# A change to a kernel

A Trainium2 kernel in Tile. Each change is traced through the code before it is run; then its result is given, and at the end why.

## The inputs

From the reference program:

~~~python
D_MODEL = 1024
BATCH = 1
SEQ = 256
DEPTH = 2
POOL_WINDOWS = (2, 4, 8, 16)
POOL_GROUP = 64
POOL_WIDTH = POOL_GROUP * len(POOL_WINDOWS)
ATTN_HEADS = 4
ATTN_HEAD_DIM = 64
ATTN_WIDTH = ATTN_HEADS * ATTN_HEAD_DIM
IDX_HEADS = 8
IDX_DIM = 64
TOPK_MAX = 256
Q_BLOCK = 128
HGRN_HEADS = 4
HGRN_EXPAND = 128
HGRN_HEAD_V = 128
HGRN_KW = HGRN_HEADS * HGRN_EXPAND
HGRN_VW = HGRN_HEADS * HGRN_HEAD_V
HGRN_CHUNK = 64
KEY_MAX = 1.0 - 1e-6
REL_BUCKETS = 32
REL_MAX_DIST = 128
D_FF = 2816
N_SUB = 3
DN_ALPHA = (2 * DEPTH) ** 0.25
DN_BETA = (8 * DEPTH) ** -0.25
LN_EPS = 1e-5
RMS_EPS = 1e-6
MIX_WIDTH = POOL_WIDTH + ATTN_WIDTH + HGRN_VW
MIX_IN_WIDTHS = (POOL_WIDTH, ATTN_WIDTH, ATTN_WIDTH, ATTN_WIDTH, IDX_HEADS * IDX_DIM, IDX_DIM, IDX_HEADS,
                 HGRN_KW, HGRN_KW, HGRN_VW, HGRN_VW, 3 * D_MODEL)
MIX_IN_WIDTH = sum(MIX_IN_WIDTHS)
MIX_SPLITS = tuple(int(s) for s in np.cumsum(MIX_IN_WIDTHS)[:-1])
GRID_W = 64
CTX_LEN = 256
N_ODD = DEPTH // 2
def setup_inputs(seed=0):
    out = dict(first_inputs(seed))
    for name, value in second_inputs(seed + 1).items():
        if name != "x":
            out[name + "_2"] = value
    return out
def setup_inputs(seed=0):
    import zlib
    import numpy as np
    out = dict(_drawn_inputs(seed))
    spreads = {}
    factors = {'b_ada': 4.404,
     'pool_scale': 8.0,
     'hgrn_lb': 8.0,
     'hgrn_norm_g': 8.0,
     'norm_ffn_g_2': 3.151,
     'ffn_conv_b_2': 7.749,
     'gla_ab_2': 8.0,
     'ml_conv_b_2': 8.0,
     'gla_norm_g_2': 7.296,
     'ml_norm_g_2': 4.635,
     'ssd_conv_b_2': 7.152,
     'ssd_d_2': 8.0,
     'ssd_norm_g_2': 3.626}
    for name, (base, spread) in spreads.items():
        noise = np.random.default_rng([zlib.crc32(name.encode()), seed]).standard_normal(out[name].shape)
        drawn = base * np.exp(spread * noise) if base else spread * noise
        out[name] = jnp.asarray(drawn.astype(out[name].dtype))
    for name, factor in factors.items():
        out[name] = (out[name] * factor).astype(out[name].dtype)
    return out
~~~

## The kernel

This version passes the check below. Parts that the changes do not touch are left out, as marked.

~~~python
import math
from contextlib import ExitStack
from itertools import chain, cycle, islice
import numpy as np
import concourse.bass as bass
import concourse.tile as tile
from concourse import mybir
from concourse._compat import with_exitstack
F32 = mybir.dt.float32
F32R = mybir.dt.float32r
U8 = mybir.dt.uint8
AF = mybir.ActivationFunctionType
OP = mybir.AluOpType
AX = mybir.AxisListType
T = 256
D = 1024
KT = 8
DFF = 2816
FT = DFF // 128
ALPHA = 4.0 ** 0.25
LEVELS = (2, 4, 8, 16, 32, 64, 128)
NEG = -3.0e38
# ... lines 23 to 29 stand in the diff
EVEN_OFF = dict(gq=0, gk=256, gv=512, gg=1024, mq=1536, mk=2048, mv=2560, mo=3072, mg=3584)
MIX_OFF = dict(a=0, q=256, k=512, v=768, qi=1024, ki=1536, wi=1600, hq=1608, hf=2120, hi=2632, hg=3144, gates=3656)
def _consts():
    u = np.arange(128)[:, None]
    t = np.arange(128)[None, :]
    f = lambda m: m.astype(np.float32)
    parts = dict(
        ident=f(u == t), flip=f(u + t == 127), off4=0.25 * f(u != t),
        cap=np.where(u >= t, 3.4e38, NEG).astype(np.float32),
        mneg_b=np.where(u >= t, 0.0, -BIG).astype(np.float32),
    )
    levf, levb, mf, mb = [], [], [], []
    for L in LEVELS:
        mt = (t // L) * L + L // 2
        right = t >= mt
        levf.append(f(np.where(right, (u >= mt) & (u <= t), (u > t) & (u < mt))))
        levb.append(f(np.where(right, (u >= mt) & (u < t), (u >= t) & (u < mt))))
        same = (u // L) == (t // L)
        s_left = u < (u // L) * L + L // 2
        tr = np.nonzero(right[0])[0]
        tl = np.nonzero(~right[0])[0]
# ... lines 51 to 53 left out
    masks = np.concatenate(mf + mb, axis=1)
    small = np.concatenate(list(parts.values()), axis=1)
    offs = {k: i * 128 for i, k in enumerate(parts)}
    both = dict(ones=np.ones((128, 128), np.float32), cf=f(u <= t), sf=f(u > t), cb=f(u >= t), sb=f(u < t))
    lev = np.concatenate(levf + levb + list(both.values()), axis=1)
    boffs = {k: 1792 + i * 128 for i, k in enumerate(both)}
    pool = []
    for w in WINDOWS:
        s, tt = u, t
        band0 = ((s <= tt) & (s > tt - w)) / np.minimum(tt + 1, w) - (s == tt)
# ... lines 64 to 66 left out
    pool = np.concatenate(pool, axis=1)
    dist = np.maximum(np.arange(384) - 127, 0)
    d32 = np.maximum(dist, 1).astype(np.float32)
    large = 16 + (np.log(d32 / np.float32(16)) / np.float32(np.log(8.0)) * np.float32(16)).astype(np.int32)
    bucket = np.where(dist < 16, dist, np.minimum(large, 31))
    onehot = f(np.arange(32)[:, None] == bucket[None, :])
    onehot = np.ascontiguousarray(onehot[:, ::-1])
    return small, offs, boffs, lev, masks, pool, onehot
_SMALL, _OFF, _BOFF, _LEV, _MASK, _POOL, _OH = _consts()
_CONSTS = {"c_small": _SMALL, "c_lev": _LEV, "c_mask": _MASK, "c_pool": _POOL, "c_oh": _OH}
_COLV = (
    ("c", 8), ("c_2", 8), ("c_ctx_2", 8), ("b_ada", 144), ("ln_g", 48), ("ln_b", 48), ("mod_b_2", 96),
# ... lines 79 to 95 left out
class _K:
    def __init__(self, ctx, tc, I, out, dbg=None):
        self.ctx, self.tc, self.nc, self.I, self.out, self.dbg = ctx, tc, tc.nc, I, out, dbg or {}
        en = ctx.enter_context
        self.cp = en(tc.tile_pool(name="consts", bufs=1))
        self.wraw = en(tc.tile_pool(name="wraw", bufs=3))
        self.wsp = en(tc.tile_pool(name="wsplit", bufs=3))
        self.st = en(tc.tile_pool(name="stream", bufs=1))
        self.pp = en(tc.tile_pool(name="psum", bufs=2, space=bass.MemoryType.PSUM))
        self.dram = en(tc.tile_pool(name="scratch", bufs=1, space=bass.MemoryType.DRAM))
# ... lines 106 to 113 stand in the diff
    def fill(self, units):
        self.credit += units
        while self.credit >= self.pace:
            self.credit -= self.pace
            next(self.filler, None)
    def run(self, gen):
        for _ in gen:
            pass
    def weave(self, *gens):
        gens = [[g, n, 0] for g, n in gens]
        while gens:
            x = min(gens, key=lambda x: (x[2] + 0.5) / x[1])
            x[2] += 1
            try:
                next(x[0])
# ... lines 129 to 132 left out
    def mm(self, out, lhsT, rhs, start=True, stop=True):
        self.nc.tensor.matmul(out, lhsT, rhs, start=start, stop=stop)
    def ps(self, shape, tag="mm"):
        return self.pp.tile(shape, F32, tag=tag, name=tag, bufs=dict(mm=2, acc=3, aux=2, gv=1)[tag])
    def tt(self, out, a, b, op, eng=None):
        (eng or self.nc.vector).tensor_tensor(out=out, in0=a, in1=b, op=op)
    def mul(self, out, a, b, eng=None):
        self.tt(out, a, b, OP.mult, eng)
    def add(self, out, a, b, eng=None):
        self.tt(out, a, b, OP.add, eng)
    def sub(self, out, a, b, eng=None):
        self.tt(out, a, b, OP.subtract, eng)
    def stt(self, out, a, s, b, op0, op1, **kw):
        self.nc.vector.scalar_tensor_tensor(out, a, s, b, op0=op0, op1=op1, **kw)
    def ts(self, out, a, s1, s2=None, op0=OP.mult, op1=OP.bypass, eng=None):
        if s2 is None:
            (eng or self.nc.vector).tensor_scalar(out, a, s1, None, op0=op0)
        else:
            (eng or self.nc.vector).tensor_scalar(out, a, s1, s2, op0=op0, op1=op1)
    def act(self, out, a, f=AF.Copy, **kw):
        self.nc.scalar.activation(out, a, f, **kw)
    def silu2(self, out, p, th):
        self.act(th, p, AF.Tanh, scale=0.5)
        self.stt(out, th, 1.0, p, OP.add, OP.mult)
# ... lines 157 to 159 left out
    def col(self, name, i, n=1):
        o = _COLO[name] + i
        return self.colv[:, o:o + n]
    def c(self, name):
        if name in _BOFF:
            return self.wr(name).bitcast(F32)
        o = _OFF[name]
        return self.small[:, o:o + 128]
    def wr(self, name):
# ... lines 169 to 175 stand in the diff
    def tmp(self, shape, tag="tof"):
        return self.st.tile(shape, F32, tag=tag, name=tag, bufs=2)
    def setup(self):
        nc, I, cp = self.nc, self.I, self.cp
        self.small = cp.tile([128, _SMALL.shape[1]], F32, name="small")
        self.ones1 = cp.tile([128, 1], F32, name="ones1")
        nc.vector.memset(self.ones1, 1.0)
        self.ident = self.c("ident")
# ... lines 184 to 186 left out
        self.cond = cp.tile([128, 24], F32, name="cond")
        with self.tc.tile_pool(name="start", bufs=4) as self.sup:
            self.mods = {(l, j): [cp.tile([128, 8], F32, name=f"m{q}{l}{j}") for q in "AB"] for l in range(2) for j in range(3)}
            self.gates = {k: self.dram.tile([1, D], F32, name=f"gate{k[0]}{k[1]}") for k in self.mods}
            loads = self.start_loads()
            next(loads)
            raw = self.sup.tile([128, 1, 128], F32, tag="vraw", name="vraw", bufs=1)
            self.vectors(0, 1, raw, [nc.scalar, nc.sync],
                         lambda: nc.scalar.dma_start(self.small[:, :128], I["c_small"][:, :128]))
# ... lines 196 to 201 stand in the diff
        nb = -(-_NCOL // 128)
        raw = pool.tile([128, 16, 128], F32, tag="big", name="vraw", bufs=1)
        self.vectors(1, nb, raw, [nc.scalar])
        nc.sync.dma_start(self.small[:, 128:], I["c_small"][:, 128:])
        for n, k in (("hgrn_norm_g", 8), ("gla_norm_g_2", 4)):
            self.ts(self.col(n, 0, k), self.col(n, 0, k), 0.5)
        self.lev = cp.tile([128, _LEV.shape[1]], F32R, name="levr")
        self.mask = cp.tile([128, _MASK.shape[1]], U8, name="mask")
        for dst, src in ((self.lev, I["c_lev"]), (self.mask, I["c_mask"])):
# ... lines 211 to 224 stand in the diff
        yield from second
    def vectors(self, b0, b1, raw, engs, loads=None):
        nc = self.nc
        for name, size in _COLV:
            src, o, r = self.I[name], _COLO[name], 0
            while r < size:
                b, q = divmod(o + r, 128)
                n = min(128 - q, size - r)
                m = (size - r) // 128 if n == 128 and b0 <= b else 1
                if b0 <= b < b1:
                    s = bass.AP(tensor=src.tensor, offset=src.offset + r * 128, ap=[[128, n], [128 * 128, m], [1, 128]])
                    engs[0].dma_start(raw[q:q + n, b - b0:b - b0 + m], s)
                    engs = engs[1:] + engs[:1]
                r += n * m
        if loads is not None:
            loads()
        for b in range(b0, b1, 4):
            p = self.ps([128, 512], "aux")
            n = min(512, _NCOL - b * 128, (b1 - b) * 128)
            for o in range(0, n, 128):
# ... lines 245 to 275 stand in the diff
        for h in range(2):
            for c in (1, 0):
                c0 = c * D + h * 512
                for k0 in range(0, KT, 4):
                    raw = self.sup.tile([128, 4, 512], F32, tag="sraw", name="sraw", bufs=8)
                    self.nc.sync.dma_start(raw, w[k0 * 128:(k0 + 4) * 128, c0:c0 + 512].rearrange("(a p) n -> p a n", p=128))
                    self.start += [(h, c, k0 + i, raw[:, i]) for i in range(4)]
                    yield
        self.x = self.st.tile([128, 2, D], F32, tag="r", name="r", bufs=1)
        self.nc.sync.dma_start(self.x, self.by_t(self.I["x"][0]))
    def start_mod(self, A, B):
        p = self.ps([128, 2, 8], "acc")
        for i, (h, c, k, raw) in enumerate(self.start):
            s = self.cond[:, k:k + 1]
            o = lambda j: p[:, c, h * 4 + j:h * 4 + j + 1]
            if k == 4:
                for j in range(4):
                    self.mm(o(j), raw[:, j * 128:(j + 1) * 128], s, i + j == 4, False)
            elif k == 0:
                acc = self.sup.tile([128, 512], F32, tag="sacc", name="sacc", bufs=4)
                self.act(acc, raw, AF.Copy, scale=s)
            else:
                self.stt(acc, raw, s, acc, OP.mult, OP.add)
            if k == KT - 1:
                for j in range(4):
                    self.mm(o(j), acc[:, j * 128:(j + 1) * 128], self.ones1, False, i == len(self.start) - 1 and j == 3)
        for c, out, plus in ((1, A, 1.0), (0, B, 0.0)):
# ... lines 303 to 329 stand in the diff
        r = raw[:, :a * n].rearrange("p (a n) -> p a n", a=a)
        if prep is not None:
            prep(r)
        else:
            self.nc.sync.dma_start(r, src)
        return r
# ... lines 336 to 352 left out
    def kcols(self, w, c0, n):
        return w[:, c0:c0 + n].rearrange("(k p) n -> p k n", p=128)
    def prod_T(self, p, W, hT, ks=range(KT)):
        for k in ks:
            self.mm3(p, (W[0][:, k], W[1][:, k]), (hT.h[:, k], hT.l[:, k]), k == ks[0], k == ks[-1])
    def dense_T(self, hT, w, c0, n, evac, prep=None):
        for b in range(0, n, 256):
            m = min(256, n - b)
            r = self.load(self.kcols(w, c0 + b, m) if prep is None else None, (KT, m), prep)
# ... lines 362 to 368 left out
    def dense_rows(self, hT, w, c0, n, evac, prep=None):
        for b in range(0, n, 256):
            m = min(256, n - b)
            r = self.load(self.kcols(w, c0 + b, m) if prep is None else None, (KT, m), prep)
            ps = [self.ps([128, 256]) for _ in range(2)]
            for k0 in (0, 4):
                W = self.wsplit(r[:, k0:k0 + 4])
                for t in range(2):
                    s = slice(t * 128, t * 128 + 128)
                    for k in range(4):
                        kk = k0 + k
                        self.mm3(ps[t][:, :m], (hT.h[:, kk, s], hT.l[:, kk, s]), (W[0][:, k], W[1][:, k]),
                                 kk == 0, kk == KT - 1)
# ... lines 382 to 385 left out
    def dense_out(self, stat, nk, w, evac, nt=2, both=False, tag="acc"):
# ... lines 387 to 389 left out
        tags = iter((tag, tag, "acc", "gv") * 2)
        acc = {}
        for kb, h in steps:
            m = next((b for b in kbs if b > kb), nk) - kb
            if kb == 0:
                for t in range(nt):
                    acc[h, t] = self.ps([128, 512], next(tags))
                if nt == 2 and not both:
                    tags = iter((tag, tag))
# ... lines 399 to 401 left out
            for a, t in [(a, t) for t in range(nt) for a in range(m)] if last else [(a, t) for a in range(m) for t in range(nt)]:
                k = kb + a
                G = stat(k)
                s = slice(t * 128, t * 128 + 128)
# ... lines 406 to 412 left out
    def to_T(self, n, A, B, hT, full=None):
        for k0 in range(0, KT, 2):
            p = self.ps([128, 2, T], "aux")
            f = p if full is None else full[:, k0:k0 + 2]
            for t in range(2):
                for k in (0, 1):
                    self.nc.tensor.transpose(p[:, k, t * 128:(t + 1) * 128],
                                             n[:, t, (k0 + k) * 128:(k0 + k + 1) * 128], self.ident)
            for k in (0, 1):
                a, b = A[:, k0 + k:k0 + k + 1], B[:, k0 + k:k0 + k + 1]
                if k:
                    self.ts(f[:, k], p[:, k], a, b, OP.mult, OP.add)
                else:
                    self.act(f[:, k], p[:, k], AF.Identity, scale=a, bias=b)
            self.split(hT.h[:, k0:k0 + 2], hT.l[:, k0:k0 + 2], f)
        return hT
    def rstd(self, out, var, eps):
        n = var.shape[-1]
        self.ts(out, var, eps, None, op0=OP.add)
# ... lines 432 to 434 left out
    def ffn(self, hT, w_in, w_out, post, tail, more):
        with self.tc.tile_pool(name="ffn", bufs=1) as fp:
            G = fp.tile([128, FT, T], F32R, name="gh")
            L = fp.tile([128, FT, T], F32R, name="gl")
            for j in range(0, FT, 2):
                rg = self.load(self.kcols(w_in, j * 128, 256), (KT, 256))
                ru = self.load(self.kcols(w_in, DFF + j * 128, 256), (KT, 256))
                more(fp, j)
                for i in range(2):
                    p = self.ps([128, 2, T])
                    m = slice(i * 128, i * 128 + 128)
                    for q, r in enumerate((rg, ru)):
# ... lines 447 to 455 left out
    def affine(self, i, r, alpha):
        both = lambda a: a[:, None, :].to_broadcast([128, 2, 512])
        for h in range(2):
            s = slice(h * 512, h * 512 + 512)
            gb = self.st.tile([128, 2, 512], F32, tag="G", name="lngb", bufs=1)
            for j, v in enumerate(("ln_g", "ln_b")):
                src = self.I[v][i // 3, i % 3, s]
                self.nc.sync.dma_start(gb[:, j], bass.AP(tensor=src.tensor, offset=src.offset, ap=[[0, 128], [1, 512]]))
            self.stt(r[:, :, s], r[:, :, s], alpha, both(gb[:, 0]), OP.mult, OP.mult)
            yield
            self.stt(r[:, :, s], both(gb[:, 1]), alpha, r[:, :, s], OP.mult, OP.add)
            yield
    def residual(self, i, r):
        if i:
            yield from self.affine(i - 1, r, ALPHA)
        else:
            for t in range(2):
                self.ts(r[:, t], r[:, t], ALPHA)
            yield
    def post_ln(self, r, Grow):
        stats = self.st.tile([128, 2, 2, 6], F32, tag="stats", name="stats", bufs=2)
        G = self.rows(self.st, Grow, D, "G")
        def evac(h, t, acc):
            s = slice(h * 512, h * 512 + 512)
# ... lines 480 to 482 left out
        def finish():
            mv = self.st.tile([128, 2, 4], F32, tag="mv", name="mv", bufs=2)
            for t in range(2):
                self.nc.vector.bn_aggr(mv[:, t, 0:2], stats[:, t])
                self.rstd(mv[:, t, 2:3], mv[:, t, 1:2], 1e-5)
                self.stt(mv[:, t, 3:4], mv[:, t, 0:1], -1.0, mv[:, t, 2:3], OP.mult, OP.mult)
                s = slice(0, 512)
                self.act(r[:, t, s], r[:, t, s], AF.Identity, scale=mv[:, t, 2:3], bias=mv[:, t, 3:4])
                s = slice(512, D)
                self.ts(r[:, t, s], r[:, t, s], mv[:, t, 2:3], mv[:, t, 3:4], OP.mult, OP.add)
# ... lines 493 to 516 stand in the diff
        l, j = divmod(i, 3)
        self.lo_pool = LO_POOL[i]
        self.pace = PACE[i]
        rest = self.residual(i, self.cur)
        st = {}
        def post():
# ... lines 523 to 528 stand in the diff
            st["f"]()
            if nxt:
                self.operand(i + 1)
            for part in PARKED[i] if i < len(PARKED) else ():
                self.run(self.park(part, pool))
        def more(pool, step):
            if step in (8, 10, 12, 14):
                next(rest, None)
# ... lines 537 to 548 left out
        if j == 1:
            self.mixer(l, hT, post, tail, more)
        else:
            self.ffn(hT, I["ffn_w_in"][l, j // 2], I["ffn_w_out"][l, j // 2], post, tail, more)
    def mix_setup(self):
        nc, I = self.nc, self.I
# ... lines 555 to 559 left out
        p = self.ps([128, 512], "aux")
# ... lines 561 to 563 left out
        self.relrow = d = self.dram.tile([4, 384], F32, name="relrow")
        nc.sync.dma_start(d, row[:4, :384])
    def bias_setup(self):
        nc, d = self.nc, self.relrow
        hank = self.st.tile([128, 4, T], F32, tag="G", name="hank", bufs=1)
        nc.sync.dma_start(hank, bass.AP(tensor=d.tensor, offset=d.offset + 1, ap=[[1, 128], [384, 4], [1, T]]))
        for h in range(2):
            p = self.ps([128, 512], "aux")
            self.mm(p, self.c("flip"), hank[:, 2 * h:2 * h + 2].rearrange("p a b -> p (a b)"))
            self.act(self.relb[:, 2 * h:2 * h + 2].rearrange("p a b -> p (a b)"), p)
    def lower_bound(self):
        nc, I = self.nc, self.I
        e = self.st.tile([128, 2, 512], F32, tag="G", name="lbe", bufs=1)
        src = I["hgrn_lb"]
        nc.sync.dma_start(e, bass.AP(tensor=src.tensor, offset=src.offset, ap=[[0, 128], [512, 2], [1, 512]]))
# ... lines 579 to 587 left out
        self.ts(self.omlb, m, -1.0, 1.0, OP.mult, OP.add)
    def mixer(self, l, hT, post, tail, more):
        I = self.I
        w = I["mix_w_in"][l]
        sgd = self.dram.tile([128, 24, T], F32, name=f"sg{l}")
        with self.tc.tile_pool(name="mix", bufs=1) as mp:
            YH = mp.tile([128, KT, T], F32R, name="yh")
            YL = mp.tile([128, KT, T], F32R, name="yl")
            with self.tc.tile_pool(name="mixin", bufs=1) as hp:
# ... lines 597 to 603 left out
            with self.tc.tile_pool(name="merge", bufs=1) as gp:
                self.merge(l, gp, YH, YL, sgd, post, more)
                tail(gp)
    def mixer_rest(self, l, h, hT, w, hp, YH, YL, sgd):
        h["sil"] = sil = hp.tile([128, 2, 512], F32, tag="key", name="hsil", bufs=1)
        yield from self.dense_rows(hT, w, MIX_OFF["hg"], 512,
                                   lambda b, m, t, p: self.silu2(sil[:, t, b:b + m], p, self.tmp([128, T], "g")))
        yield from self.pool_mix(l, hT, w, hp, YH, YL)
        def ev(i, p):
            if i % 2 == 0:
                self.sgt = hp.tile([128, 2, T], F32, tag="sgt", name="sgt", bufs=1)
            self.act(self.sgt[:, i % 2], p, AF.Tanh, scale=0.5)
# ... lines 616 to 619 left out
        I = self.I
# ... lines 621 to 634 left out
                p2 = self.ps([128, T], "aux")
# ... lines 636 to 678 left out
            p = self.ps([128, 2, 2, 2, 64], "acc")
# ... lines 680 to 691 left out
                p = self.ps([128, 2, 128], "acc")
# ... lines 693 to 710 left out
        self.act(v, v, AF.Ln, scale=-1.0, bias=1.0)
# ... lines 712 to 718 left out
            p = self.ps([128, 2, T], "aux")
# ... lines 720 to 723 left out
        return dict(gh=gh, gl=gl, qT=qT, v=v, kT=kT)
# ... lines 725 to 737 left out
                    p = self.ps([128, 512], "acc")
# ... lines 739 to 760 left out
            p = self.ps([128, 128], "acc")
            self.mm(p, Z[:, 0, 7], Z[:, 1, 7])
            self.act(S[:, 2], p)
            po = self.ps([128, 2, 128], "acc")
# ... lines 765 to 772 left out
    def head_norm(self, p, mult, eps=1e-6):
# ... lines 774 to 790 left out
    def attention_in(self, hT, w, ap):
# ... lines 792 to 794 left out
        wT = self.tmp([128, T], "silu")
# ... lines 796 to 804 left out
        p = self.ps([128, 2, 8], "aux")
# ... lines 806 to 809 left out
    def attention(self, a, hT, w, ap, YH, YL):
# ... lines 811 to 816 left out
        for t in (1, 0):
# ... lines 818 to 820 left out
            for h in range(0, 8, 4):
                rl = [ap.tile([128, 2, T], F32, tag="rl", name="rl", bufs=2) for _ in range(2)]
                for a in range(2):
                    p = self.ps([128, 2, T], "aux")
# ... lines 825 to 827 left out
                for hh in range(h, h + 4):
                    s = wi[:, t, hh:hh + 1]
                    x = rl[hh % 2][:, (hh - h) // 2, :n]
                    if hh == 0:
                        self.ts(sc[:, :n], x, s)
                    else:
                        self.stt(sc[:, :n], x, s, sc[:, :n], OP.mult, OP.add)
                yield
            self.ts(sc[:, :n], sc[:, :n], idx_scale)
# ... lines 837 to 843 left out
            self.ts(sc[:, :n], sc[:, :n], LOWEST, None, OP.is_equal)
            self.ts(sc[:, :n], sc[:, :n], 1.0, BIG, OP.subtract, OP.mult)
# ... lines 846 to 848 left out
        yield from self.dense_T(hT, w, MIX_OFF["q"], 512, lambda i, p: self.act(qk[:, i], p))
        yield from self.dense_rows(hT, w, MIX_OFF["v"], 256, lambda b, m, t, p: self.act(v[:, t, b:b + m], p))
        for t in (1, 0):
            n = 128 * (t + 1)
            tok = slice(t * 128, t * 128 + 128)
            sc = scs[t]
            lg = ap.tile([128, 4, T], F32, tag="lg", name="lg", bufs=1)
            for a in range(2):
                p = self.ps([128, 2, T], "aux")
                for j in range(2):
                    self.mm(p[:, j, :n], q[half(a), j, tok], kk[half(a), j, :n])
                self.stt(lg[:, a:4:2, :n], p[:, :, :n], 64 ** -0.5, self.relb[:, a:4:2, T - n:], OP.mult, OP.add)
# ... lines 861 to 863 left out
            for h in range(4):
                self.act(lg[:, h, :n], lg[:, h, :n], AF.Exp, bias=mx[:, 0, h:h + 1], accum_out=mx[:, 1, h:h + 1])
            nc.vector.reciprocal(mx[:, 2], mx[:, 1])
            for h in range(4):
                self.ts(lg[:, h, :n], lg[:, h, :n], mx[:, 2, h:h + 1])
            yield
            yb = self.ps([128, 2, 128], "aux")
            for h in range(4):
                p = self.ps([128, T], "aux")
                pt = ap.tile([128, T], F32, tag="pt", name="pt", bufs=2)
                for s in range(t + 1):
                    nc.tensor.transpose(p[:, s * 128:(s + 1) * 128], lg[:, h, s * 128:(s + 1) * 128], self.ident)
# ... lines 876 to 882 left out
    def pool_mix(self, l, hT, w, ap, YH, YL):
        nc, I = self.nc, self.I
        a = ap.tile([128, 2, T], F32, name="pa")
        yield from self.dense_rows(hT, w, MIX_OFF["a"], 256, lambda b, m, t, p: self.act(a[:, t, b:b + m], p))
# ... lines 887 to 891 left out
        for j in range(2):
# ... lines 893 to 895 left out
            for g in range(2):
                o = slice(g * 64, g * 64 + 64)
                gs = slice((2 * j + g) * 64, (2 * j + g) * 64 + 64)
# ... lines 899 to 904 left out
            self.mm(p2, pw[:, j], f)
            f2 = self.tmp([128, T], "silu")
            self.ts(f2, p2, self.col("pool_scale", l * 2 + j))
            self.split(YH[:, j], YL[:, j], f2)
            yield
    def second_mods(self):
# ... lines 911 to 917 stand in the diff
                for q, cc, plus in ((0, c + 1, 1.0), (1, c, 0.0)):
                    yield from self.gemv_cols(w, cc * D, [8, 16][:ns], self.col("mod_b_2", layer * 48 + cc * 8, 8),
                                              [M[:, s, q] for s in range(ns)], plus)
                for s in range(ns):
                    self.mul(M[:, s, 0], M[:, s, 0], self.col(g, layer * 8, 8))
                    self.mods2[layer, j, s] = (M[:, s, 0], M[:, s, 1])
                cc = c + 2
                ns = 1 if layer else 2
                rows = self.dram.tile([ns, D], F32, name=f"gates2{layer}{j}")
                for s in range(ns):
                    self.gates2[layer, j, s] = rows[s]
                yield from self.gemv_rows(w, cc * D, [8, 16][:ns], self.col("mod_b_2", layer * 48 + cc * 8, 8), rows)
    def square_sum(self, x, ss):
        junk = self.tmp([128, x.shape[-1]])
        self.act(junk, x, AF.Square, accum_out=ss)
# ... lines 933 to 938 left out
    def rms(self, ss):
# ... lines 940 to 942 left out
        self.ts(v, v, 1.0 / D, None)
        self.rstd(v, v, 1e-6)
        return v
    def rms_rows(self, x, ss, n):
        v = self.rms(ss)
        for t in range(2):
            self.act(n[:, t, :512], x[:, t, :512], AF.Copy, scale=v[:, t:t + 1])
            self.ts(n[:, t, 512:], x[:, t, 512:], v[:, t:t + 1])
    def gated(self, r, G, ss=None):
        def evac(h, t, acc):
            s = slice(h * 512, h * 512 + 512)
            self.mul(acc, acc, G[:, s])
            self.add(r[:, t, s], r[:, t, s], acc)
            if ss is not None:
                self.square_sum(r[:, t, s], ss[:, t, h:h + 1])
        return evac
    def softlogs(self, zs, spaces):
        for z, a in zip(zs, spaces):
            self.stt(a, z, -1.0, z, OP.mult, OP.min)
        for a in spaces:
            self.act(a, a, AF.Exp)
        for a in spaces:
            self.act(a, a, AF.Ln, bias=1.0)
        for z, a in zip(zs, spaces):
            self.stt(z, z, 0.0, a, OP.min, OP.subtract)
    def conv3(self, p, wname, w0, stride, bname, bi, out):
        v = lambda a: a.rearrange("p (s t) -> p s t", t=T)
        self.act(out, p, AF.Identity, scale=self.col(wname, w0 + stride), bias=self.col(bname, bi))
        self.stt(v(out)[:, :, 1:], v(p)[:, :, :T - 1], self.col(wname, w0), v(out)[:, :, 1:], OP.mult, OP.add)
        self.stt(v(out)[:, :, :T - 1], v(p)[:, :, 1:], self.col(wname, w0 + 2 * stride), v(out)[:, :, :T - 1], OP.mult, OP.add)
        self.silu2(out, out, p)
    def gla_in(self, o, hT, s, gp, ep):
        nc, I = self.nc, self.I
# ... lines 976 to 983 left out
        self.add(one, self.ident[:, 16:17], self.ident[:, 48:49])
        yield from self.dense_T(hT, w, 0, 80, lambda i, p: self.act(r1T[:80], p[:80], AF.Identity, bias=one[:80]), prep=prep)
        o["qT"] = qT = gp.tile([128, 2, T], F32, tag="gq", name="gq", bufs=1)
        o["kT"] = kT = gp.tile([128, 2, T], F32, tag="gk", name="gk", bufs=1)
        vs = self.sp.tile([128, 2, D], F32, tag="big", name="gvsil", bufs=1)
        o["v"], o["sil"] = v, sil = vs[:, :, 0:512], vs[:, :, 512:D]
        def ev(i, p):
            if i < 2:
                self.act(qT[:, i], p, AF.Copy, scale=64 ** -0.5)
            else:
                self.act(kT[:, i - 2], p)
        yield from self.dense_T(hT, w, EVEN_OFF["gq"], 512, ev)
        o["gates"] = gates = ep.tile([128, 2, 16], F32, tag="mgates", name="mgates", bufs=2)
        gb = self.rows(gp, I["ml_gate_b_2"][0], 16, "gateb")
        p = self.ps([128, 2, 16], "aux")
        for t in range(2):
            nc.tensor.transpose(p[:, t], r1T[64:80, t * 128:(t + 1) * 128], self.ident[64:80, 64:80])
        self.add(gates, p, gb[:, None, :].to_broadcast([128, 2, 16]))
        yield from self.dense_rows(hT, w, EVEN_OFF["gv"], 512, lambda b, m, t, p: self.act(v[:, t, b:b + m], p))
# ... lines 1003 to 1011 left out
            p = [self.ps([128, 256], "aux") for _ in range(2)]
# ... lines 1013 to 1027 left out
    def gla(self, o, s, gp, Y):
# ... lines 1029 to 1033 left out
        for j in range(2):
            ZF = gp.tile([128, 2, 2, 128], F32, tag="gzf", name="gzf", bufs=1)
            S = gp.tile([128, 2, 2, 128], F32, tag="gs", name="gs", bufs=1)
            X = gp.tile([128, 2, 2, 128], F32, tag="gx", name="gx", bufs=1)
# ... lines 1038 to 1040 left out
            for qc, kc, d in dirs:
                Z = gp.tile([128, 2, 8, 128], F32, tag="gz", name="gz", bufs=1)
                cs = slice(d * 256 + j * 128, d * 256 + j * 128 + 128)
                for t in range(2):
                    late = t == (1 - d)
                    mm2 = lambda p, c, tt, a, b: (self.mm(p, lah[:, tt, cs], c, a, False),
                                                  self.mm(p, lal[:, tt, cs], c, False, b))
                    p = self.ps([128, 512], "acc")
                    mm2(p, self.lev[:, d * 896:d * 896 + 512], t, True, True)
                    self.act(Z[:, t, 0:4].rearrange("p a b -> p (a b)"), p, AF.Exp)
                    p = self.ps([128, 512], "acc")
# ... lines 1052 to 1054 left out
                    p = self.ps([128, 128], "acc")
# ... lines 1056 to 1081 left out
                    p = self.ps([128, 128], "acc")
# ... lines 1083 to 1087 left out
                    p = self.ps([128, 2, 128], "acc")
# ... lines 1089 to 1091 left out
                    p = self.ps([128, 256], "acc")
# ... lines 1093 to 1100 left out
                po = self.ps([128, 2, 128], "acc")
# ... lines 1102 to 1124 left out
        nc, I = self.nc, self.I
# ... lines 1126 to 1142 left out
    def mlstm(self, o, s, ep, Y, big):
        nc = self.nc
        qT, kT, v1, gates = (o[k] for k in ("mq", "mk", "v1", "gates"))
# ... lines 1146 to 1152 left out
            p = self.ps([128, 2, T], "aux")
# ... lines 1154 to 1169 left out
            p = self.ps([128, 2, 3, 4], "aux")
# ... lines 1171 to 1197 left out
                p = self.ps([128, 2, 128], "aux")
# ... lines 1199 to 1208 left out
                    pst = self.ps([128, 130], "aux")
# ... lines 1210 to 1213 left out
                pe = self.ps([128, 3, 128], "aux")
# ... lines 1215 to 1227 left out
                pn = self.ps([128, 2, 130], "gv")
# ... lines 1229 to 1235 left out
                    pi = self.ps([128, 2, 130], "gv")
# ... lines 1237 to 1265 left out
        while (0, 0, 1) not in getattr(self, "mods2", ()):
# ... lines 1267 to 1309 left out
    def even(self, xc):
        nc, I = self.nc, self.I
        hc, hl = self.hc, self.hl
        with self.tc.tile_pool(name="even", bufs=1) as ep:
# ... lines 1314 to 1321 left out
            with self.tc.tile_pool(name="gla", bufs=1) as gp:
# ... lines 1323 to 1350 left out
            with self.tc.tile_pool(name="late", bufs=1) as lp:
# ... lines 1352 to 1370 left out
    def conv_ffn(self, layer, ss, xc=None):
        nc, I = self.nc, self.I
# ... lines 1373 to 1377 left out
        with self.tc.tile_pool(name="cffn", bufs=1) as fp:
# ... lines 1379 to 1439 left out
        nc, I = self.nc, self.I
# ... lines 1441 to 1445 left out
        p = self.ps([128, 4, 64], "aux")
# ... lines 1447 to 1474 left out
            p2 = self.ps([128, 4, 128], "gv")
# ... lines 1476 to 1482 left out
        p = self.ps([128, 4, 128], "gv")
# ... lines 1484 to 1487 left out
    def odd_group(self, o, g, K, gp, Y, big):
# ... lines 1489 to 1516 left out
        for t in range(2):
            tok = slice(t * 128, t * 128 + 128)
            p = self.ps([128, 128], "aux")
# ... lines 1520 to 1528 left out
            for hq in range(2):
                h0 = g * 8 + hq * 4
                pe = self.ps([128, 512], "aux")
# ... lines 1532 to 1546 left out
                for a in range(4):
                    c0 = (hq * 4 + a) * 64
                    self.mm(py[:, c0:c0 + 64], E[:, a], x[:, t, c0:c0 + 64])
# ... lines 1550 to 1561 left out
            self.act(y, z[:, t], AF.Square, accum_out=ss)
            self.ts(ss, ss, 1.0 / 512, None)
            self.rstd(ss, ss, 4e-6)
            self.ts(z[:, t], z[:, t], ss)
            yield
        for _ in self.rows_to_T(z, [self.col("ssd_norm_g_2", g * 4 + k) for k in range(4)], lambda k: Y[:, g * 4 + k], "aux"):
            yield
    def odd(self):
        nc, I = self.nc, self.I
        hT = self.hT
        with self.tc.tile_pool(name="odd", bufs=1) as gp:
# ... lines 1573 to 1577 left out
            for _ in range(3):
                next(first)
# ... lines 1580 to 1584 left out
            next(first)
# ... lines 1586 to 1588 left out
            p = self.ps([128, 2, 64], "aux")
            q = [slice(d * 32, d * 32 + 32) for d in range(2)]
# ... lines 1591 to 1594 left out
            self.stt(wendc, wendc, 0.25, dtc, OP.mult, OP.mult)
            p = self.ps([128, 3, 2, 64], "aux")
            for d in range(2):
                for i, c in enumerate((("cf", "sf"), ("cb", "sb"))[d]):
# ... lines 1599 to 1603 left out
            self.stt(wend, wend, 0.25, dt, OP.mult, OP.mult)
# ... lines 1605 to 1611 left out
            G = self.rows(self.st, self.gates2[1, 0, 0], D, "G")
# ... lines 1613 to 1616 left out
            self.weave((self.odd_group(o, 3, K, gp, Y, "mm"), 14), (islice(out, 5), 3))
            split(12)
            self.run(out)
        return ss
    def second_block(self):
        xc = self.dram.tile([128, 2, D], F32, name="xc")
        with self.tc.tile_pool(name="second", bufs=1) as self.sp:
            with self.tc.tile_pool(name="evenT", bufs=1) as self.hp:
                self.hl = self.pair(self.hp, KT, T, "hl")
# ... lines 1626 to 1632 stand in the diff
                ss, css = self.even(xc)
            self.dump("s000", self.r)
            self.dump("s100", xc)
            with self.tc.tile_pool(name="restT", bufs=1) as hp:
                self.hT = self.pair(hp, KT, 2 * T, "hT")
                self.hl, self.hc = self.hT.tokens(slice(0, T)), self.hT.tokens(slice(T, 2 * T))
                self.context(xc, css, self.mods2[0, 1, 1])
                self.layers(xc, ss)
    def layers(self, xc, ss):
# ... lines 1642 to 1653 left out
        for t in range(2):
            for h in range(2):
                s = slice(h * 512, h * 512 + 512)
                self.stt(r[:, t, s], r[:, t, s], v[t], G[:, s], OP.mult, OP.mult)
                self.nc.sync.dma_start(self.by_t(self.out[0])[:, t, s], r[:, t, s])
@with_exitstack
def _body(ctx, tc, I, out, dbg=None):
    k = _K(ctx, tc, I, out, dbg)
    k.gctx = tc.tile_pool(name="gemv", bufs=2, side="right")
    k.gp = k.gctx.__enter__()
# ... lines 1664 to 1666 left out
_INS = (
    "x", "c", "w_ada", "b_ada", "ln_g", "ln_b", "ffn_w_in", "ffn_w_out", "mix_w_in", "pool_w", "pool_scale", "rel_bias",
    "hgrn_lb", "hgrn_norm_g", "w_branch", "w_out", "c_2", "ctx_2", "c_ctx_2", "mod_w_2", "mod_b_2", "norm_mix_g_2",
    "norm_ffn_g_2", "final_norm_g_2", "ffn_w_up_2", "ffn_conv_w_2", "ffn_conv_b_2", "ffn_w_down_2", "even_w_in_2",
    "gla_a1_2", "gla_a2_2", "gla_ab_2", "ml_conv_w_2", "ml_conv_b_2", "ml_gate_b_2", "gla_norm_g_2", "ml_norm_g_2",
    "even_w_out_2", "ssd_w_in_2", "ssd_conv_w_2", "ssd_conv_b_2", "ssd_dt_bias_2", "ssd_a_log_2", "ssd_d_2",
    "ssd_norm_g_2", "ssd_w_out_2",
)
def kernel(**inputs):
    import concourse.bacc as _bacc
# ... lines 1677 to 1684 stand in the diff
    with tile.TileContext(nc) as tc:
        _body(tc, I, out)
    r = _run(nc, [arrays], core_ids=[0])
    return r.results[0]["out_0_dram"]
~~~

## The check

Each version is built for the chip and then run in the instruction-level simulator with its race detector on. The run must end, and the outputs must be finite and agree with the reference within bounds. A version can fail by a data race, a semaphore race, a deadlock, NaN or inf, wrong values, a read of memory that it has not written, or a refusal by the build. The simulator fills memory that was never written with NaN and refuses most reads of bytes that still belong to an earlier tile. Tile gives a tile its slot at its first write; tiles of one tag take their slots in the order in which the code first writes them, while other ready work may be reordered; a deadlock over slots is found when the kernel is built.

## Change 1, to the kernel above

~~~diff
--- before.py
+++ after.py
@@ -23,7 +23,7 @@
 LOWEST = -3.4e38
 BIG = 1.0e30
 WINDOWS = (2, 4, 8, 16)
-PACE = (6, 6.5, 8, 7, 7.5, 6.5)
+PACE = (1.5, 1.625, 2, 1.75, 1.875, 1.625)
 LO_POOL = (4, 4, 4, 4, 4, 5)
 PARKED = ((), (0,), (1, 2), (3, 4), (5,))
 FIRST_PARKED = [bool(x) for x in PARKED].index(True)
@@ -106,8 +106,7 @@
         self.gp = None
         self.nsplit = 0.0
         self.lo_pool = 4
-        self.filler, self.credit, self.pace = iter(()), 0, 6
-        self.late = None
+        self.filler, self.credit, self.pace = iter(()), 0, 1.5
     def dump(self, name, ap):
         if name in self.dbg:
             self.nc.gpsimd.dma_start(self.dbg[name], ap)
@@ -169,7 +168,6 @@
         o = _BOFF[name]
         return self.lev[:, o:o + 128]
     def rows(self, pool, src, n, tag, bufs=1):
-        self.flush()
         t = pool.tile([128, n], F32, tag=tag, name=tag, bufs=bufs)
         self.nc.sync.dma_start(t, bass.AP(tensor=src.tensor, offset=src.offset, ap=[[0, 128], [1, n]]))
         return t
@@ -196,6 +194,7 @@
             self.run(loads)
             self.act(self.cond, self.col("c", 0, 24), AF.Silu)
             self.start_mod(*self.mods[0, 0])
+            self.cond_rows()
         self.filler = self.all_mods()
     def more_setup(self, pool):
         nc, I, cp = self.nc, self.I, self.cp
@@ -211,14 +210,14 @@
             n = dst.shape[1]
             for o in range(0, n, 1024):
                 m = min(1024, n - o)
-                raw = self.gp.tile([128, 1024], F32, tag="graw", name="craw", bufs=3)
+                raw = self.gp.tile([128, 1024], F32, tag="graw", name="craw", bufs=2)
                 nc.sync.dma_start(raw[:, :m], src[:, o:o + m])
                 nc.vector.tensor_copy(dst[:, o:o + m], raw[:, :m])
     def all_mods(self):
         second = self.second_mods()
         for k in self.mods:
             if k == (1, 0):
-                yield from islice(second, 5)
+                yield from islice(second, 17)
             if k != (0, 0):
                 yield from self.first_mod(*k)
             yield from self.first_gate(*k)
@@ -245,31 +244,38 @@
                 m = min(128, n - o)
                 nc.tensor.transpose(p[:, o:o + m], raw[:m, b - b0 + o // 128], self.ident[:m, :m])
             nc.vector.tensor_copy(self.colv[:, b * 128:b * 128 + n], p[:, :n])
-    def gemv(self, w, c0, conds):
-        self.flush()
-        accs = [self.gp.tile([128, 512], F32, tag=f"acc{i}", name=f"acc{i}", bufs=1) for i in range(len(conds))]
-        for k0 in range(0, KT, 2):
-            raw = self.gp.tile([128, 2, 512], F32, tag="graw", name="graw", bufs=3)
-            self.nc.sync.dma_start(raw, w[k0 * 128:(k0 + 2) * 128, c0:c0 + 512].rearrange("(a p) n -> p a n", p=128))
-            for a in range(2):
-                k = k0 + a
-                for acc, cd in zip(accs, conds):
-                    s = self.cond[:, cd + k:cd + k + 1]
-                    if k == 0:
-                        self.act(acc, raw[:, a], AF.Copy, scale=s)
-                    else:
-                        self.stt(acc, raw[:, a], s, acc, OP.mult, OP.add)
-        return accs
+    def cond_rows(self):
+        self.crow = self.dram.tile([24, 128], F32, name="crow")
+        p = self.ps([24, 128], "aux")
+        self.nc.tensor.transpose(p, self.cond, self.ident)
+        r = self.sup.tile([24, 128], F32, tag="crow", name="crow", bufs=1)
+        self.act(r, p)
+        self.nc.scalar.dma_start(self.crow, r)
+        self.having = None
+    def spread(self, conds):
+        two = conds[0] > 0
+        if self.having != two:
+            self.having = two
+            self.cb = self.gp.tile([128, 2, D], F32, tag="cb", name="cb", bufs=1)
+            n = 1 + two
+            self.nc.sync.dma_start(self.cb[:, :n], bass.AP(tensor=self.crow.tensor, offset=self.crow.offset + (D if two else 0),
+                                                          ap=[[0, 128], [D, n], [1, D]]))
+        return [self.cb[:, cd // 16] for cd in conds]
+    def gemv(self, wT, c0, conds, outs):
+        for k in range(KT):
+            cb = self.spread(conds)
+            raw = self.gp.tile([128, D], F32, tag="graw", name="graw", bufs=2)
+            self.nc.sync.dma_start(raw, wT[c0 + k * 128:c0 + k * 128 + 128])
+            for c, out in zip(cb, outs):
+                x = raw if c is cb[-1] else self.gp.tile([128, D], F32, tag="gx", name="gx", bufs=1)
+                self.stt(x, raw, 1.0, c, OP.mult, OP.mult, accum_out=out[:, k:k + 1])
+            if k < KT - 1:
+                yield
     def gemv_cols(self, w, c0, conds, bias, outs, plus=0.0):
-        for h in range(2):
-            s = slice(h * 4, h * 4 + 4)
-            accs = self.gemv(w, c0 + h * 512, conds)
-            p = self.ps([128, 2, 4], "gv")
-            for i, (acc, out) in enumerate(zip(accs, outs)):
-                for k in range(4):
-                    self.mm(p[:, i, k:k + 1], acc[:, k * 128:(k + 1) * 128], self.ones1)
-                self.stt(out[:, s], p[:, i], plus, bias[:, s], OP.add, OP.add)
-            yield
+        yield from self.gemv(w, c0, conds, outs)
+        for out in outs:
+            self.stt(out, out, plus, bias, OP.add, OP.add)
+        yield
     def start_loads(self):
         self.start = []
         w = self.I["w_ada"][0]
@@ -303,27 +309,17 @@
             self.stt(out, p[:, c], plus, self.col("b_ada", c * 8, 8), OP.add, OP.add)
     def gemv_rows(self, w, c0, conds, bias, out, scale=1.0, plus=0.0):
         n = len(conds)
-        for h in range(2):
-            accs = self.gemv(w, c0 + h * 512, conds)
-            p = self.ps([128, 2, 4], "gv")
-            u = self.gp.tile([128, 2, 4], F32, tag="gu", name="gu", bufs=2)
-            for i, acc in enumerate(accs):
-                for k in range(4):
-                    self.mm(p[:, i, k:k + 1], acc[:, k * 128:(k + 1) * 128], self.ones1)
-                self.stt(u[:, i], p[:, i], plus, bias[:, h * 4:h * 4 + 4], OP.add, OP.add)
-            def rest(h=h, u=u):
-                q = self.ps([8, 128], "gv")
-                r = self.gp.tile([8, 128], F32, tag="gr", name="gr", bufs=2)
-                self.nc.tensor.transpose(q[:4 * n], u.rearrange("p i k -> p (i k)")[:, :4 * n], self.ident)
-                self.ts(r[:4 * n], q[:4 * n], scale)
-                for i in range(n):
-                    self.nc.sync.dma_start(out[i, h * 512:h * 512 + 512].rearrange("(k p) -> k p", p=128), r[4 * i:4 * i + 4])
-            self.late = rest
-            yield
-    def flush(self):
-        late, self.late = self.late, None
-        if late is not None:
-            late()
+        u = self.gp.tile([128, 2, 8], F32, tag="gu", name="gu", bufs=2)
+        yield from self.gemv(w, c0, conds, [u[:, i] for i in range(n)])
+        for i in range(n):
+            self.stt(u[:, i], u[:, i], plus, bias, OP.add, OP.add)
+        yield
+        q = self.ps([16, 128], "gv")
+        r = self.gp.tile([16, 128], F32, tag="gr", name="gr", bufs=1)
+        self.nc.tensor.transpose(q[:8 * n], u.rearrange("p i k -> p (i k)")[:, :8 * n], self.ident)
+        self.act(r[:8 * n], q[:8 * n], AF.Copy, scale=scale)
+        for i in range(n):
+            self.nc.sync.dma_start(out[i].rearrange("(k p) -> k p", p=128), r[8 * i:8 * i + 8])
     def load(self, src, shape, prep=None):
         a, n = shape
         raw = self.wraw.tile([128, 2048], F32, tag="raw", name="raw")
@@ -493,24 +489,31 @@
         return evac, finish
     def first_mod(self, l, j):
         A, B = self.mods[l, j]
-        w, i = self.I["w_ada"][l], l * 3 + j
+        i = l * 3 + j
         for c, out, plus in ((1, A, 1.0), (0, B, 0.0)):
-            yield from self.gemv_cols(w, (j * 3 + c) * D, [0], self.col("b_ada", l * 72 + (j * 3 + c) * 8, 8), [out], plus)
-        u = self.gp.tile([128, 8], F32, tag="mu", name="mu", bufs=1)
+            yield from self.gemv_cols(self.I["c_adaT"][l], (j * 3 + c) * D, [0], self.col("b_ada", l * 72 + (j * 3 + c) * 8, 8), [out], plus)
+        u = self.gp.tile([128, 2, 8], F32, tag="gu", name="mu", bufs=2)[:, 0]
         self.mul(u, A, self.col("ln_b", i * 8 - 8, 8))
         self.add(B, B, u)
         self.mul(A, A, self.col("ln_g", i * 8 - 8, 8))
+        self.ready.add(f"mod{l}{j}")
     def first_gate(self, l, j):
         c = (j * 3 + 2) * D
-        yield from self.gemv_rows(self.I["w_ada"][l], c, [0], self.col("b_ada", l * 72 + (j * 3 + 2) * 8, 8), self.gates[l, j], 0.5, 1.0)
+        yield from self.gemv_rows(self.I["c_adaT"][l], c, [0], self.col("b_ada", l * 72 + (j * 3 + 2) * 8, 8), self.gates[l, j], 0.5, 1.0)
+        self.ready.add(f"gate{l}{j}")
+    def need(self, what):
+        while what not in self.ready:
+            next(self.filler)
     def first_block(self, n):
         self.cur = self.x
+        self.ready = {"mod00"}
         with self.tc.tile_pool(name="first", bufs=1) as self.fbp:
             self.operand(0)
             for i in range(n):
                 self.sub_block(i, self.hT, i + 1 < n)
     def operand(self, i, hT=None):
         self.hT = self.pair(self.fbp, KT, T, "hT") if hT is None else hT
+        self.need("mod%d%d" % divmod(i, 3))
         self.to_T(self.cur, *self.mods[divmod(i, 3)], self.hT)
     def sub_block(self, i, hT, nxt, before=None):
         I = self.I
@@ -523,6 +526,7 @@
             if before is not None:
                 before()
             self.run(rest)
+            self.need(f"gate{l}{j}")
             evac, st["f"] = self.post_ln(self.cur, self.gates[l, j][0])
             return evac
         def tail(pool):
@@ -911,7 +915,7 @@
         I = self.I
         self.mods2, self.gates2 = {}, {}
         for layer in range(2):
-            w = I["mod_w_2"][layer]
+            w = I["c_modT"][layer]
             for j, (c, g) in enumerate(((0, "norm_mix_g_2"), (3, "norm_ffn_g_2"))):
                 ns = 1 if layer and j else 2
                 M = self.cp.tile([128, 2, 2, 8], F32, name=f"mod2{layer}{j}")
@@ -1626,7 +1630,6 @@
                 self.operand(5, self.hl)
                 self.sub_block(5, self.hl, False, lambda: self.load_context(self.sp, self.hp))
                 self.run(self.filler)
-                self.flush()
                 self.gctx.__exit__(None, None, None)
                 self.r = self.cur
                 self.lo_pool = 5
@@ -1677,8 +1680,9 @@
     from concourse.bass_utils import run_bass_kernel_spmd as _run
     nc = _bacc.Bacc("TRN2", target_bir_lowering=False, num_devices=1)
     arrays, I = {}, {}
-    for name in _INS + tuple(_CONSTS):
-        a = np.ascontiguousarray(_CONSTS[name] if name in _CONSTS else inputs[name])
+    more = dict(_CONSTS, c_adaT=np.swapaxes(inputs["w_ada"], 1, 2), c_modT=np.swapaxes(inputs["mod_w_2"], 1, 2))
+    for name in _INS + tuple(more):
+        a = np.ascontiguousarray(more[name] if name in more else inputs[name])
         arrays[f"in_{name}_dram"] = a
         I[name] = nc.dram_tensor(f"in_{name}_dram", a.shape, mybir.dt.from_np(a.dtype), kind="ExternalInput").ap()
     out = nc.dram_tensor("out_0_dram", (1, T, D), F32, kind="ExternalOutput").ap()
~~~

### Trace

1. The hunks in order.
   - `PACE` and the initial `pace` are divided by four.
   - `self.late`, `flush()` and its calls go.
   - `cond_rows()` is added in `setup`, with a PSUM "aux" tile, a `sup` tile and a DRAM tile `crow`.
   - Tag "graw" drops to 2 slots.
   - `islice(second, 5)` becomes 17.
   - `gemv` becomes a generator on VectorE over a transposed weight, with tags "cb", "graw" and "gx".
   - `gemv_cols` and `gemv_rows` follow it; "gu" is [128,2,8], and "gr" is [16,128] with one slot.
   - `first_mod` puts `mu` on tag "gu".
   - `ready` and `need` are added in `operand` and `post`.
   - `c_adaT` and `c_modT` become kernel inputs.

2. Pace. An old `gemv` step covered eight k tiles of 512 columns, 2 MiB; a new step covers 128 rows of 1024, 512 KiB. Columns took 2 yields and now take 7 + 1 = 8; rows likewise 2 and 8. Dividing the pace by four keeps the rate. `mods2[0,0]` came after 4 yields and now comes after 16, so 17 matches 5 in registering it.

3. `cond_rows`. `self.cond` is [128,24], written by the Silu just before. The transpose gives p[24,128] with `ident` [128,128], loaded by the callback handed to `vectors(0, 1, ...)`. ScalarE copies it to `r`, and a DMA writes `crow`, so flat element i·128+p holds cond[p,i]. Vector 0 occupies 0..1023, vector 1 1024..2047, vector 2 2048..3071. `spread` reads at offset 0 with n=1, or offset D with n=2. `cd // 16` gives 0 for 0 and 8, and 1 for 16: right in all three cases. The read goes through `self.crow.tensor` on the sync queue while the write is on the scalar queue. The Trainium skill (DMA: Bandwidth & Descriptors) orders such DMAs by the completion semaphore alone. `crow` is a pool tile, so the dependency is tracked by its accesses, and Tile emits that wait.

4. Does a stale `cb` get used after a mode change? The suspended `second` generator runs with two=True, then `first_mod(1,0)` sets two=False and takes a new "cb" tile in the only slot. `spread(conds)` stands inside the k loop and its views are used before the yield. On resuming, `having` differs and the tile is loaded again. All readers of the old tile were issued before the new first write, so the slot frees. No stale view survives.

5. `gemv` arithmetic. For k=0, `raw` is wT rows c0..c0+127 on partitions, 1024 inputs along the free axis; the product with the broadcast cond, summed to `out[:,0]`, gives output c0+p. k=3 gives c0+384+p, and k=7 c0+896+p. That is the layout of `bias`, eight columns of 128, and of the old halves h·4+k. With two conds the first product goes to "gx" and the last in place over `raw`; `c is cb[-1]` compares objects of the same list. So `raw` is destroyed only after its other reader. Both SBUF inputs start at partition 0, so the two-quadrant hang of the Trainium skill (VectorE: DVE Perf Modes) does not apply. That `accum_out` sums when op1 is mult rests on the builder; the existing `**kw` of `stt` permits it, but no printed line exercises it there.

6. `gemv_rows`. For n=1, `u[:,0]` has 8 written columns and only 8·n=8 are transposed, so the unwritten second half is not read. For n=2, 16 columns fill q[16,128]. The output is (sum + plus + bias)·scale, as before. Rows 8i..8i+7 go to `out[i]` as (k p). The DMA reads SBUF, and ScalarE reads the PSUM; both are legal.

7. Can tag "gu" deadlock? After the 17th yield, `second` is suspended inside `gemv_rows` with its `u` half written. Meanwhile (1,0), (1,1) and (1,2) each write a `mu` and a gate `u` on the same two-slot tag. The held `u` keeps one slot until `yield from second`. Each `mu` is dead after `self.add(B, B, u)`; each gate `u` after its transpose. All six are first written one after another in code order, and each ends before the next begins. Tile allocates a slot from the free pool rather than by turn, so the second slot serves all six while the first stays held. The suspicion closes on that allocation rule; strict rotation would block here.

8. PSUM "gv". The old code took this one slot for every half product; now only the final transpose of a row product takes it, and `act` releases it at once. `need(gate)` runs in `post` before `post_ln`.

9. Do readers follow their writers without `flush`? `ready.add("gate..")` follows the whole `gemv_rows`, whose last lines are the DMAs to the gate row. `post` calls `need` before `rows` reads it. `ready.add("mod..")` follows the last multiplication of A, and `operand` waits for it. `gates2` is registered early, before its rows are written, but `self.run(self.filler)` drains the generator, the code after its last yield included, before `gctx` closes and `even` starts. `ready` is set in `first_block`; `setup` only assigns `filler`, so no printed line advances it earlier.

10. First use of late columns. `mul(u, A, ln_b)` is reached at the 25th filler step, about 37.5 units, against the 7th at 42 before. `colv` block 0 holds 24 + 104 columns, so the `b_ada` columns 24+24..24+47 needed are present. `ln_b` comes from `more_setup`, whose call is left out; the shift is small.

11. Space. The "gemv" pool had 4096 + 12288 + about 1.1 KiB, and now has 8192 + 8192 + 4096 + 640, so growth is about 3.6 KiB. The total cannot be formed. `crow` in the start pool adds 512 bytes.

12. Inputs. `np.swapaxes(inputs["w_ada"], 1, 2)` made contiguous gives output-major rows, and `I["c_adaT"][l]` slices 128 of them. Both names are declared by the loop over `more` before any use.

13. Weighing. No certain fault was met. The riskiest new access is the "gu" tile held across the switch of generators, closed by free-slot allocation with every other tile of the tag finishing in turn. The DRAM broadcast of `crow` is closed by Tile's tracking. The residue is space and the unseen `more_setup` call. The forecast is a pass.

Verdict before the run: it passes the check (chance of passing: 73 in 100).

### Result

The version passed the check. It also gave the right result on a Trainium2 chip.

## Why change 1 passed

A near version deadlocked:

~~~text
DeadlockException: Deadlock detected!
Tile cb_9178 (needed by I-9179, InstDMACopy from kernel.py::261) is waiting for a slot of tag 'cb' (without tag= or offset=, a tile's tag is its name) of pool 'gemv' (bufs=1); all of that tag's slots are held by cb_4624.
Tile gu_5779 (needed by I-5782, InstTensorScalarPtr from kernel.py::145) is waiting for a slot of tag 'gu' (without tag= or offset=, a tile's tag is its name) of pool 'gemv' (bufs=1); all of that tag's slots are held by gu_4582.
[cut]
~~~

From that version to this one:

~~~diff
--- before.py
+++ after.py
@@ -310,5 +310,5 @@
     def gemv_rows(self, w, c0, conds, bias, out, scale=1.0, plus=0.0):
         n = len(conds)
-        u = self.gp.tile([128, 2, 8], F32, tag="gu", name="gu", bufs=1)
+        u = self.gp.tile([128, 2, 8], F32, tag="gu", name="gu", bufs=2)
         yield from self.gemv(w, c0, conds, [u[:, i] for i in range(n)])
         for i in range(n):
@@ -493,5 +493,5 @@
         for c, out, plus in ((1, A, 1.0), (0, B, 0.0)):
             yield from self.gemv_cols(self.I["c_adaT"][l], (j * 3 + c) * D, [0], self.col("b_ada", l * 72 + (j * 3 + c) * 8, 8), [out], plus)
-        u = self.gp.tile([128, 8], F32, tag="mu", name="mu", bufs=1)
+        u = self.gp.tile([128, 2, 8], F32, tag="gu", name="mu", bufs=2)[:, 0]
         self.mul(u, A, self.col("ln_b", i * 8 - 8, 8))
         self.add(B, B, u)
~~~

The result holds because tag "gu" has two slots: `u = self.gp.tile([128, 2, 8], F32, tag="gu", name="gu", bufs=2)`. `islice(second, 17)` stops `second` after 8 + 8 column yields, at the first yield of `gemv_rows`. Only column 0 of each half of its `u` is written, so that tile stays held while `first_mod` and `first_gate` run for (1,0), (1,1) and (1,2). Those six "gu" tiles each end in turn and use the other slot.

With `bufs=1` the build found a cycle. The message names the tiles; the roles given here are likely. gu_4582 is the suspended `u`, and gu_5779 a gate's `u` waiting for its slot. The stalled gate product still has to read cb_4624, so cb_4624 is not released. cb_9178, the reload when `second` resumes, waits for it, and without that reload gu_4582 cannot be finished. Moving `mu` onto "gu" adds three short users while that `u` is held, which the second slot also serves.

The deciding rule comes from the message: a tile waits while all slots of its tag are held. That a suspended generator keeps its slot follows from the code. The near version gave no program.

The trace in hindsight. Step 7 decided it: it found the tile held across the generator switch and the second slot that serves the other six. Its "half written" is false: at the 17th yield one of eight columns per cond is written. Step 11's "about 3.6 KiB" is also off: 17504 bytes become 21120, growth 3616, about 3.5 KiB. Step 4 frees the "cb" slot from code order alone; the near run shows that this also needs the second "gu" slot. The pass settles the doubts on `accum_out` with mult, on space, and on the left-out `more_setup` call that step 10 rested on. Strict rotation in step 7 is not run.

To carry over. When a change turns a helper into a generator that yields after first writing a pool tile, count every tile of that tag first written while it is suspended, and check that a free slot remains for them.
